# A change to a kernel

A Trainium2 kernel in raw Bass. Each change is traced through the code before it is run; then its result is given, and at the end why.

## The inputs

From the reference program:

~~~python
D_MODEL = 1024
BATCH = 1
SEQ = 256
DEPTH = 2
N_MIXERS = 2
N_POOL_LAYERS = (DEPTH + 1) // 2
N_ATTN_LAYERS = DEPTH // 2
POOL_WINDOWS = (2, 4, 8, 16)
POOL_GROUPS = len(POOL_WINDOWS)
POOL_CH = D_MODEL // POOL_GROUPS
ATTN_PATTERNS = ((128, 1), (512, 4), (2048, 16))
N_ATTN_GROUPS = len(ATTN_PATTERNS)
HEAD_DIM = 64
N_HEADS = D_MODEL // HEAD_DIM
Q_BLOCK = 128
N_EXPERTS = 64
TOP_K = 8
N_EXPERT_GROUPS = 8
TOPK_GROUPS = 4
D_EXPERT = 256
D_SHARED = 256
ROUTED_SCALE = 2.5
EXPERT_ROWS = 256
ALPHA = (2 * DEPTH) ** 0.25
BETA = (8 * DEPTH) ** -0.25
LN_EPS = 1e-5
kernel_name = "hybrid_pool_dilated_attn_moe_deepnorm"
F32 = jnp.float32
_drawn_inputs = setup_inputs
def setup_inputs(seed: int = 0) -> dict:
    key = jax.random.key(seed)
    ks = jax.random.split(key, 22)
    D = D_MODEL
    def nrm(k, shape, std):
        return jax.random.normal(k, shape, F32) * std
    return {
        "x": nrm(ks[0], (BATCH, SEQ, D), 1.0),
        "c": nrm(ks[1], (BATCH, D), 1.0),
        "ada_w": nrm(ks[2], (DEPTH, D, 6 * D), 0.2 * D ** -0.5),
        "ada_b": nrm(ks[3], (DEPTH, 6 * D), 0.02),
        "pool_w_in": nrm(ks[4], (N_POOL_LAYERS, D, D), D ** -0.5),
        "pool_w_grp": nrm(ks[5], (N_POOL_LAYERS, POOL_GROUPS, POOL_CH, POOL_CH), POOL_CH ** -0.5),
        "pool_scale": 1.0 + nrm(ks[6], (N_POOL_LAYERS, D), 0.1),
        "pool_w_out": nrm(ks[7], (N_POOL_LAYERS, D, D), BETA * D ** -0.5),
        "attn_w_in": nrm(ks[8], (N_ATTN_LAYERS, D, N_ATTN_GROUPS * 3 * D), D ** -0.5),
        "attn_w_out": nrm(ks[9], (N_ATTN_LAYERS, D, D), BETA * D ** -0.5),
        "ln1_g": 1.0 + nrm(ks[10], (DEPTH, D), 0.05),
        "ln1_b": nrm(ks[11], (DEPTH, D), 0.02),
        "router_w": nrm(ks[12], (DEPTH, D, N_EXPERTS), D ** -0.5),
        "router_b": nrm(ks[13], (DEPTH, N_EXPERTS), 0.01),
        "exp_w_gu": nrm(ks[14], (DEPTH, N_EXPERTS, D, 2 * D_EXPERT), D ** -0.5),
        "exp_w_down": nrm(ks[15], (DEPTH, N_EXPERTS, D_EXPERT, D), BETA * D_EXPERT ** -0.5),
        "sh_w_gu": nrm(ks[16], (DEPTH, D, 2 * D_SHARED), D ** -0.5),
        "sh_w_down": nrm(ks[17], (DEPTH, D_SHARED, D), BETA * D_SHARED ** -0.5),
        "ln2_g": 1.0 + nrm(ks[18], (DEPTH, D), 0.05),
        "ln2_b": nrm(ks[19], (DEPTH, D), 0.02),
    }
def setup_inputs(seed=0):
    import zlib
    import numpy as np
    out = dict(_drawn_inputs(seed))
    spreads = {}
    factors = {}
    for name, (base, spread) in spreads.items():
        noise = np.random.default_rng([zlib.crc32(name.encode()), seed]).standard_normal(out[name].shape)
        drawn = base * np.exp(spread * noise) if base else spread * noise
        out[name] = __import__('jax').numpy.asarray(drawn.astype(out[name].dtype))
    for name, factor in factors.items():
        out[name] = (out[name] * factor).astype(out[name].dtype)
    return out
~~~

## The kernel

This version passes the check below. Parts that the changes do not touch are left out, as marked.

~~~python
import math
from contextlib import ExitStack
import numpy as np
import concourse.bass as bass
from concourse import mybir
F32 = mybir.dt.float32
F32R = mybir.dt.float32r
BF16 = mybir.dt.bfloat16
I32 = mybir.dt.int32
ALU = mybir.AluOpType
ACT = mybir.ActivationFunctionType
AX = mybir.AxisListType
P = 128
D = 1024
KD = D // P
T = 256
TT = T // P
LAYERS = 2
MODS = 6
# ... lines 20 to 25 left out
HD = 64
HEADS = 16
HB = 4
BATCHES = HEADS // HB
BCOL = HB * HD
E = 64
# ... lines 32 to 34 left out
HID = 256
KH = HID // P
# ... lines 37 to 45 left out
HALF = 512
# ... lines 47 to 49 left out
C_ID, C_TRI, C_SLOT, C_LOW = 0, 128, 256, 320
C_SEL, C_ONE = 384, 385
C_WORDS = 386
COL_COND, COL_POOL, COL_BIAS, COL_NORM = 0, 8, 16, 80
COL_WORDS = 128
ADA_SLICES = 2 * MODS * LAYERS
# ... lines 56 to 89 left out
        self.engine, self.sem, self.n = engine, sem, 0
# ... lines 91 to 96 left out
def build(nc, a, out):
    ctx = ExitStack()
    with ctx:
# ... lines 100 to 109 left out
        hT = sb("h_transposed", [P, KD, T])
        lnp = sb("norm_gain_bias", [P, 2, D])
        cst = sb("constants", [P, C_WORDS])
        cbf = sb("constants_bf16", [P, 2 * P], BF16)
        ident2 = sb("identity_twice", [P, E])
        acc = sb("modulation_sums", [P, 2, HALF])
        cols = sb("columns", [P, COL_WORDS])
        scale = sb("h_scale", [P, 4, KD])
        shiftc = sb("h_shift", [P, 4, KD])
        unused = sb("unused", [P, 1])
# ... lines 120 to 124 left out
        mv = sb("mean_variance", [P, TT, 2])
        rstd = sb("inverse_deviation", [P, TT])
        shift = sb("norm_shift", [P, TT])
        score = sb("router_scores", [P, TT, E])
        sel = sb("router_selection", [P, TT, E])
        mask = sb("expert_mask", [P, TT, E])
        maskb = sb("expert_mask_bf16", [P, TT, E], BF16)
# ... lines 132 to 149 left out
        PS = ctx.enter_context(nc.psum_tensor("psum", [P, 8, HALF], F32))
        ident = cst[:, C_ID:C_ID + P]
        trib, onesb = (cbf[:, n * P:(n + 1) * P] for n in range(2))
        BGU, BD, BG = 4, 5, 7
        def phase(name, byte, shape, dt=F32):
            return nc.alloc_sbuf_tensor_at(name, shape, dt, offset=arena + 4 * UNITS * UNIT + byte)
        def in_route(name, n, shape, dt=F32):
            return nc.alloc_sbuf_tensor_at(name, shape, dt, offset=at_route + 4 * TT * E * n)
        selm = in_route("selection_masked", 0, [P, TT, E])
        lgT = in_route("logits_T", 0, [P, T])
        rep = in_route("selection_replaced", 1, [P, TT, E])
# ... lines 161 to 163 left out
        idw = in_route("identity_and_weights", 0, [P, 2, TT, P + 2 * OCT], F32R)
        def in_weights(name, unit, shape, dt=F32, byte=0):
            return nc.alloc_sbuf_tensor_at(name, shape, dt, offset=arena + 4 * UNIT * unit + byte)
        XgT = [slots0, phase("slots_of_tokens1", 0, [P, KD, OCT * SLOTS])]
        at_hT = arena + 4 * (UNITS * UNIT + 12288 + TT * D + 2 * D + KD * OCT * SLOTS)
        tmp = phase("residual_or_h", 0, [P, TT, D])
        hsh = phase("shared_hidden", 8192, [P, TT, HID])
        HTs = phase("shared_hidden_T", 10240, [P, KH, T])
        sgs = phase("shared_gate", 10240, [P, TT, HID])
        rw = phase("router_weights", 12288, [P, KD, E])
        hfs = phase("h_parts", 16384, [P, 2, TT, KD, P], F32R)
        yw = phase("slot_rows", 32768, [P, 2, D], F32R)
        hx = phase("hidden", 40960, [P, HID])
        sg = phase("gate", 41984, [P, HID])
        HT = phase("hidden_T", 43008, [P, KH, P])
        PT = phase("slots_T", 44032, [P, T], F32R)
        Pm = [phase("slot_matrix0", 45056, [P, TT, OCT * SLOTS], F32R),
              nc.alloc_sbuf_tensor_at("slot_matrix1", [P, TT, OCT * SLOTS], F32R, offset=at_hT + 4096)]
        zT = phase("window_means_T", 0, [P, KD, T])
        u = phase("pool_in", 16384, [P, TT, D])
        y1T = phase("pool_mixed_T", 24576, [P, KD, T])
        more_sums = phase("more_modulation_sums", 8192, [P, 2, HALF])
        w_grp = phase("pool_group_weights", 32768, [P, 4, 2, 2 * P])
# ... lines 187 to 225 left out
        def gu_w(s):
            return units(3 * s, 2).rearrange("p (k n) -> p k n", k=KD)
        def dn_w(s):
            return units(3 * s + 2, 1).rearrange("p (k n) -> p k n", k=KH)
# ... lines 230 to 236 left out
        ada_in = {u0: sem(f"ada_in{u0}") for u0 in (0, 2, 4, 6, "S", "X")}
        ada_mm, ada_copied, ada_acc = sem("ada_mm"), sem("ada_copied"), sem("ada_accumulated")
        sum_mm, sum_read, gate_in = sem("ada_sum_mm"), sem("ada_sum_read"), [sem(f"gate_bias_in{i}") for i in range(2)]
# ... lines 240 to 242 left out
        hT_act, hT_dve = sem("hT_act"), sem("hT_dve")
# ... lines 244 to 248 left out
        y_ready = sem("mixer_or_experts_ready")
        y_read = sem("y_read")
        var_ready, dev_ready, stat_ready, norm_ready = sem("var_ready"), sem("dev_ready"), sem("stat_ready"), sem("norm_ready")
        x_ready = [sem(f"x_ready{t}") for t in range(TT)]
        lnp_in, rw_in, rb_in = sem("lnp_in"), sem("rw_in"), sem("rb_in")
        hi_ready, lo_ready = sem("hi_ready"), sem("lo_ready")
        logits_T_mm, logits_T = sem("logits_T_mm"), sem("logits_T")
        logits_mm, sig_ready, mask_ready, rank_mm, sel_used = (sem(n) for n in ("logits_mm", "sig_ready", "mask_ready", "rank_mm", "sel_used"))
        waves_ready = sem("waves_ready")
        sh_gu, sh_silu, sh_h, sh_T, sh_HT, sh_dn = (sem(n) for n in ("sh_gu", "sh_silu", "sh_h", "sh_T", "sh_HT", "sh_dn"))
        shw_in = sem("shared_in")
# ... lines 260 to 292 left out
        def proj_of_head(h):
            hb, hh = h // HB, h % HB
            if hb >= BATCHES - 2:
                before, after = ([0, 1], [2]) if hh == 0 else ([3, 4], [5]) if hh == 1 else ([6, 7], [8])
                if h >= HEADS - HB - 1:
# ... lines 298 to 301 left out
        def scores_late(h):
            return h % HB == HB - 1 and h // HB < BATCHES - 2
        def out_of_head(h):
            return {HEADS - 5: (0, 1), HEADS - 4: (2, 3), HEADS - 3: (4, 5), HEADS - 2: (6,)}.get(h, ())
# ... lines 306 to 318 stand in the diff
            return ((0, 2), (4, 5))[half][t]
        def z_bank(g):
            return (1, 3, 0, 2)[g]
        def y1_bank(g):
# ... lines 323 to 334 left out
        def gain(engine, ops, step, n, tiles=range(TT)):
# ... lines 336 to 338 left out
            if n in (0, 2):
                engine.wait_ge(hi_ready, TT * (n // 2 + 1))
                engine.wait_ge(lo_ready, TT * (n // 2 + 1))
            for t in tiles:
                engine.wait_ge(norm_ready, TT * n + t + 1)
# ... lines 344 to 348 left out
        def slice_lower(ops, n):
            ops.tensor_tensor(wr[n % 3][:, 1], slice_w(n), wr[n % 3][:, 0].bitcast(F32), ALU.subtract).then_inc(w_lo, 1)
        @block.sync
        def _(sp):
# ... lines 353 to 358 left out
            sp.dma_start(cst[:, :], a["consts"]).then_inc(const_in, 16)
# ... lines 360 to 383 left out
            def shared(L):
                sp.dma_start(gu_w(3), a["sh_w_gu"][L].rearrange("(p k) n -> p k n", k=KD)).then_inc(shw_in, 16)
                sp.dma_start(dn_w(3), a["sh_w_down"][L].rearrange("(p k) n -> p k n", k=KH)).then_inc(shw_in, 16)
            def experts(L):
# ... lines 388 to 390 left out
                def load_gu(e, s):
                    sp.dma_start(gu_w(s), gu_all[:, e]).then_inc(lo.gu_in[s], 16)
                def load_dn(e, s):
                    sp.dma_start(dn_w(s), dn_all[:, e]).then_inc(lo.dn_in[s], 16)
                for e in range(3):
                    if L == 0:
                        sp.wait_ge(ada_acc, (3, 4, 5)[e])
                        if e == 2:
                            sp.wait_ge(ada_acc, 6)
                            load_ada(11)
                            sp.wait_ge(y_ready, 2 * TT)
# ... lines 402 to 404 left out
                sp.wait_ge(sh_gu, TT * (L + 1))
                load_gu(3, 3)
                sp.wait_ge(sh_dn, L + 1)
                load_dn(3, 3)
                def load_quad(first, pairs_before):
                    for n in range(2):
# ... lines 411 to 414 left out
                        for i in range(2):
                            sp.dma_start(gu_w(2 * n + i), gu_all[:, bass.ds(srcs[i], 1)].rearrange("p e k n -> p (e k) n")).then_inc(lo.gu_in[2 * n + i], 16)
                        sp.wait_ge(lo.dn_mm, halves)
                        for i in range(2):
                            sp.dma_start(dn_w(2 * n + i), dn_all[:, bass.ds(srcs[i], 1)].rearrange("p e k n -> p (e k) n")).then_inc(lo.dn_in[2 * n + i], 16)
# ... lines 420 to 453 left out
            sp.wait_ge(y_ready, 4 * TT)
# ... lines 455 to 464 left out
            sp.wait_ge(o_ready, HEADS)
            shared(1)
            sp.wait_ge(y_ready, 6 * TT)
# ... lines 468 to 473 left out
        def _(pool):
# ... lines 475 to 480 left out
            def load_router(L):
                pool.dma_start(rw[:, :, :], a["router_w"][L].rearrange("(p k) e -> p k e", k=KD)).then_inc(rw_in, 16)
            def load_router_bias(L):
                pool.dma_start(rb[:, :], a["router_b"][L][None, :].broadcast_to([P, E])).then_inc(rb_in, 16)
            def load_gate(L, i):
                row = (2, 5)[i]
                pool.dma_start(gate[:, i, :], a["ada_b"][L][None, row * D:(row + 1) * D].broadcast_to([P, D])).then_inc(gate_in[i], 16)
            pool.wait_ge(ada_mm, 3)
            for i in range(2):
                load_gate(0, i)
# ... lines 491 to 500 stand in the diff
                    pool.wait_ge(sh_silu, TT * L + t + 1)
                    G.tensor_tensor(hsh[:, t], hsh[:, t], sgs[:, t], ALU.mult).then_inc(sh_h, 1)
            def first_values(L):
                lo = loops[L]
# ... lines 505 to 514 stand in the diff
            gain(pool, G, step, 0)
            load_norm(1)
            pool.wait_ge(y_read, 2 * TT)
            load_gate(1, 0)
            pool.wait_ge(sel_used, 1)
            load_router_bias(1)
            pool.wait_ge(y_read, 4 * TT)
            load_gate(1, 1)
            pool.wait_ge(proj_copied, 1)
            gain(pool, G, step, 1)
# ... lines 525 to 531 stand in the diff
            gain(pool, G, step, 2)
            load_norm(3)
            gain(pool, G, step, 3, (0,))
        @block.scalar
        def _(act):
            copy = nc.scalar.copy
            act.wait_ge(cols_in, 16)
            nc.scalar.activation(csil[:, :], cols[:, COL_COND:COL_COND + KD], ACT.Silu).then_inc(cond_ready, 1)
            def ada_copy(n):
# ... lines 541 to 543 left out
                copy(sums(n), PS[:, sum_bank(n), :]).then_inc(ada_copied, 1)
            def modulated(m, t, half, mms):
                act.wait_ge(hT_mm, mms)
                for k in range(4 * half, 4 * half + 4):
                    last = nc.scalar.activation(hT[:, k, t * P:(t + 1) * P], hT_chunk(m, t, k), ACT.Identity,
                                                bias=shiftc[:, m, k:k + 1], scale=scale[:, m, k:k + 1])
                last.then_inc(hT_act, 1)
            ada_copy(0)
            ada_copy(1)
            for half in range(2):
                act.wait_ge(sum_read, 2 * half + 2)
# ... lines 555 to 558 left out
            for half in range(2):
                for t in range(TT):
                    act.wait_ge(u_mm, 2 * half + t + 1)
                    copy(u[:, t, half * HALF:(half + 1) * HALF], PS[:, u_bank(half, t), :]).then_inc(u_act, 1)
            for g in range(4):
                act.wait_ge(z_mm, g + 1)
                copy(zT[:, 2 * g:2 * g + 2, :], PS[:, z_bank(g), :].rearrange("p (k t) -> p k t", k=2)).then_inc(z_act, 1)
            for k in range(KD):
                act.wait_ge(y1_mm, k // 2 + 1)
                nc.scalar.activation(y1T[:, k, :], PS[:, y1_bank(k // 2), (k % 2) * T:(k % 2 + 1) * T], ACT.Copy,
                                     scale=cols[:, COL_POOL + k:COL_POOL + k + 1]).then_inc(y1_act, 1)
            def load_sqrt():
# ... lines 571 to 581 stand in the diff
                def slots_act(b, k, bank):
                    return nc.scalar.activation(XgT[b][:, k, :], PS[:, bank, :], ACT.Identity,
# ... lines 584 to 612 stand in the diff
                nw = act.value_load(waves[0:1, 0:1], min_val=1, max_val=T // SLOTS)
                with act.Fori(0, nw) as w:
                    with act.Fori(0, NO // 2) as g:
                        for i in range(8):
                            n = (w * (NO // 2) + g) * 8 + i
                            act.wait_ge(lo.gu_mm, n + 1)
                            nc.scalar.activation(sg[:, :], PS[:, BGU, 0:HID], ACT.Silu).then_inc(lo.silu, 1)
                            act.wait_ge(lo.tr, n + 1)
                            copy(HT[:, :, :], PS[:, BD, 0:KH * P].rearrange("p (k s) -> p k s", k=KH)).then_inc(lo.HT, 1)
                            act.wait_ge(lo.fill, n * 2 + 10)
                            slots_act(1 - i // 4, 2 * (i % 4) + 1, BGU).then_inc(lo.copy_act, 1)
                            act.wait_ge(lo.PT, n + 2)
                            for half in range(2):
                                act.wait_ge(lo.dn_mm, n * 2 + (half + 1))
                                nc.scalar.activation(yw[:, 0, half * HALF:(half + 1) * HALF], PS[:, BD + half, :], ACT.Copy,
                                                     scale=wslot[:, 0:1]).then_inc(lo.yh, 1)
            moe(0)
            def slice_high(n):
                if n < SLICES:
# ... lines 632 to 634 left out
                    copy(wr[n % 3][:, 0], slice_w(n)).then_inc(w_hi, 1)
# ... lines 636 to 643 left out
            act.wait_ge(sum_read, 16)
            for t in range(TT):
                act.wait_ge(hT_mm, 8 + 2 * t + 1)
                for k in range(4):
                    last = nc.scalar.activation(tmp[:, t, k * P:(k + 1) * P], hT_chunk(2, t, k), ACT.Identity,
                                                bias=shiftc[:, 2, k:k + 1], scale=scale[:, 2, k:k + 1])
# ... lines 650 to 652 left out
                for half in range(2):
                    ks = slice(4 * half, 4 * half + 4)
                    copy(tokens_in(hThi, ks, t), tokens_out(t, ks)).then_inc(hT_act, 1)
            slice_high(1)
            slice_high(2)
            def projected(n):
                hb, j = n // 9, n % 9
                act.wait_ge(proj_mm, n + 1)
                nc.scalar.activation(qkv[:, hb % 2, j // 3, j % 3], PS[:, 6 + n % 2, :], ACT.Copy,
                                     scale=HD ** -0.5 if j % 3 == 0 else 1.0).then_inc(proj_copied, 1)
# ... lines 663 to 666 left out
            def mixed_high(b):
                act.wait_ge(o_ready, HB * (b + 1))
                copy(hThi[:, 2 * b:2 * b + 2], mixedT[:, 2 * b:2 * b + 2]).then_inc(hT_act, 1)
            def softmax(h):
# ... lines 671 to 675 left out
                for j in range(2):
                    nc.scalar.activation(sp_[:, j], sp_[:, j], ACT.Copy, scale=zinv[:, j:j + 1]).then_inc(p_ready, 1)
# ... lines 678 to 680 left out
            for h in range(HEADS):
# ... lines 682 to 685 left out
                copy(pT[:, 0], PS[:, 2, :]).then_inc(pT_act, 1)
# ... lines 687 to 694 left out
                if h >= HEADS - HB:
                    act.wait_ge(o_mm, h + 1)
                    copy(o_in(hThi, h), o_out()).then_inc(hT_act, 1)
# ... lines 698 to 703 left out
        def _(dve):
            step = Steps(dve, dve_steps)
            V = nc.vector
            copy = V.tensor_copy
            dve.wait_ge(cond_ready, 1)
            copy(crep[:, :, :], csil[:, :, None].broadcast_to([P, KD, 32])).then_inc(ident_ready, 1)
# ... lines 710 to 712 left out
            V.memset(onesb, 1.0).then_inc(ident_ready, 1)
# ... lines 714 to 728 left out
            def ada_final(n):
# ... lines 730 to 741 left out
                bias = cols[:, at:at + 4]
# ... lines 743 to 759 left out
            def modulated(m, t, half, mms):
                dve.wait_ge(hT_mm, mms)
                for k in range(4 * half, 4 * half + 4):
                    last = V.tensor_scalar(hT[:, k, t * P:(t + 1) * P], hT_chunk(m, t, k), scale[:, m, k:k + 1], shiftc[:, m, k:k + 1],
                                           ALU.mult, ALU.add)
                last.then_inc(hT_dve, 1)
# ... lines 766 to 793 left out
            def deviation(n, t):
# ... lines 795 to 797 left out
                V.scalar_tensor_tensor(shift[:, t:t + 1], mv[:, t, 0:1], -1.0, rstd[:, t:t + 1], ALU.mult, ALU.mult).then_inc(stat_ready, 1)
            def norm(n):
                dve.wait_ge(sum_read, (6, 12, 18, 24)[n])
                if n:
                    for t in range(TT):
                        dve.wait_ge(x_ready[t], n)
                residual(n, 0, 0)
                residual(n, 0, 1)
                variance(n, 0)
                if n == 0:
                    deviation(n, 0)
                    ada_final(6)
                    ada_final(7)
                    residual(n, 1, 0)
                else:
                    residual(n, 1, 0)
                    deviation(n, 0)
                residual(n, 1, 1)
                variance(n, 1)
                if n == 0:
                    ada_final(8)
                    ada_final(9)
                deviation(n, 1)
            def route(L):
                dve.wait_ge(rb_in, 16 * (L + 1))
                dve.wait_ge(sig_ready, L + 1)
                V.tensor_tensor(sel[:, :, :], score[:, :, :], bc_t(rb[:, :]), ALU.add).then_inc(sel_used, 1)
# ... lines 825 to 862 left out
                copy(maskb[:, :, :], mask[:, :, :]).then_inc(mask_ready, 1)
# ... lines 864 to 882 left out
                dve.wait_ge(rank_mm, L + 1)
# ... lines 884 to 895 left out
                V.tensor_scalar(waves[:, 1:2], more[:, :], float(E // 2), -1.0, ALU.mult, ALU.add)
                V.tensor_scalar(waves[:, 2:3], more[:, :], float(E), -2.0, ALU.mult, ALU.add)
                copy(waves[:, 0:1], more[:, :]).then_inc(waves_ready, 1)
                dve.wait_ge(waves_ready, L + 1)
            def slot_matrix(lo, b, first):
                r = rank[:, :, bass.ds(first, OCT)] if not isinstance(first, int) else rank[:, :, first:first + OCT]
                w = w2x[:, :, bass.ds(first, OCT), :] if not isinstance(first, int) else w2x[:, :, first:first + OCT, :]
                V.tensor_tensor(Pm[b][:, :, :].rearrange("p t (e s) -> p t e s", e=OCT), r[:, :, :, None].broadcast_to([P, TT, OCT, SLOTS]),
                                cst[:, C_SLOT:C_SLOT + SLOTS][:, None, None, :].broadcast_to([P, TT, OCT, SLOTS]), ALU.is_equal)
                copy(idw[:, b, :, P:].rearrange("p t (e i) -> p t e i", i=2), w.bitcast(F32)).then_inc(lo.P, 1)
            def moe(L):
                lo = loops[L]
# ... lines 908 to 916 stand in the diff
                slot_matrix(lo, 0, 0)
                dve.wait_ge(sh_gu, TT * (L + 1))
                slot_matrix(lo, 1, OCT)
                V.memset(negmax[:, :], 0.0).then_inc(lo.h, 1)
# ... lines 921 to 923 left out
                nw = dve.value_load(waves[0:1, 0:1], min_val=1, max_val=T // SLOTS)
                with dve.Fori(0, nw) as w:
                    with dve.Fori(0, NO // 2) as g:
                        for i in range(8):
                            n = (w * (NO // 2) + g) * 8 + i
                            dve.wait_ge(lo.silu, n + 1)
                            V.tensor_tensor(hx[:, :], sg[:, :], PS[:, BGU, HID:2 * HID], ALU.mult).then_inc(lo.h, 1)
# ... lines 931 to 940 left out
                            for half in range(2):
                                dve.wait_ge(lo.yh, n * 2 + (half + 1))
                                c = slice(half * HALF, (half + 1) * HALF)
                                V.scalar_tensor_tensor(yw[:, 1, c], PS[:, BD + half, :], wslot[:, 0:1], yw[:, 0, c].bitcast(F32),
                                                       ALU.mult, ALU.subtract).then_inc(lo.yl, 1)
# ... lines 946 to 960 left out
            dve.wait_ge(sum_read, 16)
            for t in range(TT):
# ... lines 963 to 967 left out
                for half in range(2):
                    ks = slice(4 * half, 4 * half + 4)
                    dve.wait_ge(hT_act, 5 + 2 * t + half)
                    V.tensor_tensor(tokens_in(hTlo, ks, t), tokens_out(t, ks), tokens_in(hThi, ks, t).bitcast(F32), ALU.subtract).then_inc(hT_dve, 1)
# ... lines 972 to 995 left out
            def mixed_low(b):
                dve.wait_ge(hT_act, 8 + b + 1)
                two = slice(2 * b, 2 * b + 2)
                V.tensor_tensor(hTlo[:, two], mixedT[:, two], hThi[:, two].bitcast(F32), ALU.subtract).then_inc(hT_dve, 1)
            head_scores(0)
            softmax_inverse(0)
            for h in range(HEADS):
                before, after = proj_of_head(h)
                early = h < HEADS - 1 and not scores_late(h)
                if early:
                    head_scores(h + 1)
                if (n := sum_of_head(h)) is not None:
                    ada_final(n)
                dve.wait_ge(t_mm, h + 1)
                copy(pT[:, 1], PS[:, 3, :]).then_inc(pT_dve, 1)
                if early:
# ... lines 1012 to 1018 stand in the diff
                dve.wait_ge(o_mm, h + 1)
                if h < HEADS - HB:
                    copy(o_in(mixedT, h), o_out()).then_inc(o_ready, 1)
                else:
                    dve.wait_ge(hT_act, h)
                    V.tensor_tensor(o_in(hTlo, h), o_out(), o_in(hThi, h).bitcast(F32), ALU.subtract).then_inc(o_ready, 1)
# ... lines 1025 to 1027 left out
                if h == HEADS - HB - 2:
                    for b in range(BATCHES - 2):
                        mixed_low(b)
                if h == HEADS - HB - 1:
                    mixed_low(BATCHES - 2)
                if h == HEADS - HB:
# ... lines 1034 to 1040 stand in the diff
            norm(3)
            gain(dve, V, step, 3, (1,))
        @block.tensor
        def _(pe):
            mm = nc.tensor.matmul
            def ada(n):
                pe.wait_ge(*loaded(n))
                if bank_read(n):
                    pe.wait_ge(sum_read, bank_read(n))
                for k in range(KD):
                    cg = 32 * (k % 4)
                    last = mm(PS[cg:cg + 32, sum_bank(n), :], crep[:, k, :], ada_w(n)[:, k, :], start=k < 4, stop=k >= 4, tile_position=(0, cg))
                last.then_inc(ada_mm, 1)
            def ada_sum(n):
# ... lines 1055 to 1059 left out
                if bank_read(n):
                    pe.wait_ge(sum_read, bank_read(n))
                one = cst[:, C_SEL:C_SEL + 1] if on_pe else cst[:, C_ONE:C_ONE + 1]
                if ada_slice[n][1] in (G1, G2):
                    mm(PS[:, sum_bank(n), :], one.broadcast_to([P, P]), sums(n), start=True, stop=True).then_inc(sum_mm, 1)
# ... lines 1065 to 1068 left out
            def transpose_h(m, t):
                if m:
                    pe.wait_ge(norm_ready, TT * (m - 1) + t + 1)
                for k in range(KD):
                    chunk = hT_chunk(m, t, k)
                    if m == 2:
                        chunk = chunk.rearrange("p (r i) -> p i r", r=4)
                    last = nc.tensor.transpose(chunk, x[:, t, k::KD], ident)
                    if k % 4 == 3:
                        last.then_inc(hT_mm, 1)
# ... lines 1079 to 1093 left out
            pe.wait_ge(hT_act, 1)
            pe.wait_ge(hT_dve, 1)
# ... lines 1096 to 1104 left out
            pe.wait_ge(hT_act, 2)
            pe.wait_ge(hT_dve, 2)
# ... lines 1107 to 1127 left out
            for t in range(TT):
                for half in range(2):
                    for k in range(KD):
# ... lines 1131 to 1133 left out
                        last = mm(PS[:, mixer_bank(0, t) + half, :], y1T[:, k, t * P:(t + 1) * P], w_out[:, k, half * HALF:(half + 1) * HALF],
                                  start=k == 0, stop=k == KD - 1)
                    last.then_inc(y_ready, 1)
                for n in (6 + 2 * t, 7 + 2 * t):
                    ada_sum(n)
# ... lines 1139 to 1176 stand in the diff
                            last = mm(PS[:, bank, :], hfs[:, s, t, k, :], Pm[b][:, t, :],
                                      start=s == 0 and t == 0, stop=s == 1 and t == TT - 1)
                    last.then_inc(lo.fill, 1)
                def scatter(done=None):
                    for t in range(TT):
                        for half in range(2):
                            for s in range(2):
                                last = mm(PS[:, 2 * t + half, :], PT[:, t * P:(t + 1) * P], yw[:, s, half * HALF:(half + 1) * HALF],
                                          start=False, stop=True, skip_group_check=True)
                            if done is not None:
                                last.then_inc(done, 1)
                pe.wait_ge(lo.P, 1)
                pe.wait_ge(lo_ready, TT * (L + 1))
                pe.wait_ge(sum_read, (12, 24)[L])
                for k in range(KD):
# ... lines 1192 to 1209 stand in the diff
                    with pe.Fori(0, NO // 2) as g:
                        it = w * (NO // 2) + g
                        for i in range(8):
                            n = it * 8 + i
                            ob, pair, ws = i // 4, i % 4, 2 * (i % 2)
                            slots = slice(pair * 2 * SLOTS, (pair + 1) * 2 * SLOTS)
# ... lines 1216 to 1272 left out
            def project(n):
# ... lines 1274 to 1276 left out
                if n == 0:
                    pe.wait_ge(sum_read, 16)
                    pe.wait_ge(hT_act, 7)
                    pe.wait_ge(hT_dve, 7)
                pe.wait_ge(w_lo, n + 1)
                w = wr[n % 3]
                for c in range(2):
                    for k in range(KD):
                        if n == 0 and c == 0 and k == 4:
                            pe.wait_ge(hT_act, 8)
                            pe.wait_ge(hT_dve, 8)
# ... lines 1288 to 1292 left out
            def out_project(c):
# ... lines 1294 to 1296 left out
                if c < 6:
                    pe.wait_ge(hT_act, 8 + q + 1)
                    pe.wait_ge(hT_dve, 8 + q + 1)
                else:
                    pe.wait_ge(o_ready, HEADS - HB + 2 * (c - 5))
                w = wr[n % 3][:, :, :, :].rearrange("p w k n -> p w (k n)").rearrange("p w (k n) -> p w k n", k=2)
                for t in range(TT):
                    for half in range(2):
# ... lines 1305 to 1307 left out
                        if c == KD - 1:
                            last.then_inc(y_ready, 1)
# ... lines 1310 to 1331 left out
            for h in range(HEADS):
# ... lines 1333 to 1363 left out
                for c in range(4):
                    for j in range(2):
                        col = (0, 1, it, it)[c] * BCOL + (2 * pair + j) * HD
                        v = qkv[:, hb % 2, (0, 0, 1, 2)[c], 2, col:col + HD]
                        last = mm(PS[j * HD:(j + 1) * HD, 2, 0:P], v, pT[:, j, c * P:(c + 1) * P], start=c == 0, stop=c == 3,
                                  tile_position=(0, j * HD))
# ... lines 1370 to 1397 left out
    for n, (g, b, L) in enumerate((("ln1_g", "ln1_b", 0), ("ln2_g", "ln2_b", 0), ("ln1_g", "ln1_b", 1))):
# ... lines 1399 to 1425 left out
~~~

## The check

Each version is built for the chip and then run in the instruction-level simulator with its race detector on. The run must end, and the outputs must be finite and agree with the reference within bounds. A version can fail by a data race, a semaphore race, a deadlock, NaN or inf, wrong values, a read of memory that it has not written, or a refusal by the build. The simulator fills memory that was never written with NaN and refuses most reads of bytes that still belong to an earlier tile.

## Change 1, to the kernel above

~~~diff
--- before.py
+++ after.py
@@ -306,13 +306,15 @@
         def place(h):
             return h // HB, h % HB // 2, h % 2
         def gemv_of_head(h):
-            return (18 + h // 2, h % 2) if h < 12 else None
+            return (18 + h // 2, h % 2) if h < 10 else (ADA_SLICES - 1, h % 2) if 12 <= h < 14 else None
         def sum_of_head(h):
-            return 17 + h // 2 if h % 2 == 0 and 2 <= h <= 10 else None
+            return (17 + h // 2 if h < 10 else 22) if h % 2 and 3 <= h <= 9 or h == 10 else None
         def mixer_bank(n, t):
             return ((4, 0), (0, 2), (6, 4), (0, 2))[n][t]
         def hT_bank(m, t):
-            return ((0, 2), (2, 4), (0, 2), (0, 2))[m][t]
+            return ((0, 2), (2, 4), (0, 2), (2, 0))[m][t]
+        def shared_bank(L, t):
+            return (0, 2)[L] + t
         def hT_chunk(m, t, k):
             return PS[:, hT_bank(m, t) + k // 4, k % 4 * P:(k % 4 + 1) * P]
         def u_bank(half, t):
@@ -491,10 +493,10 @@
             load_norm(0)
             load_router_bias(0)
             load_router(0)
-            def lower_h(L):
-                pool.wait_ge(y_ready, 2 * TT * (2 * L + 1))
+            def lower_h():
+                pool.wait_ge(y_ready, 2 * TT)
                 for t in range(TT):
-                    pool.wait_ge(hi_ready, TT * L + t + 1)
+                    pool.wait_ge(hi_ready, t + 1)
                     G.tensor_tensor(hfs[:, 1, t], x[:, t].rearrange("p (q k) -> p k q", k=KD), hfs[:, 0, t].bitcast(F32), ALU.subtract).then_inc(lo_ready, 1)
             def shared_hidden(L):
                 for t in range(TT):
@@ -505,10 +507,10 @@
                 if L == 0:
                     pool.wait_ge(ada_mm, 5)
                 else:
-                    pool.wait_ge(y_ready, 6 * TT)
+                    pool.wait_ge(norm_ready, TT * 2 + TT)
                 G.memset(yw[:, :, :].bitcast(F32), 0.0).then_inc(lo.yl, 1)
                 G.memset(PT[:, :].bitcast(F32), 0.0).then_inc(lo.PT, 1)
-            lower_h(0)
+            lower_h()
             first_values(0)
             shared_hidden(0)
             pool.wait_ge(loops[0].h, 3)
@@ -525,7 +527,6 @@
             load_norm(2)
             pool.wait_ge(o_ready, HEADS)
             load_router(1)
-            lower_h(1)
             first_values(1)
             shared_hidden(1)
             pool.wait_ge(loops[1].h, 3)
@@ -571,11 +572,15 @@
                 nc.scalar.activation(unused[:, :], cst[:, C_ONE:C_ONE + 1], ACT.Sqrt)
             def norm(n, tiles=range(TT)):
                 for t in tiles:
-                    act.wait_ge(var_ready, TT * n + t + 1)
-                    nc.scalar.activation(rstd[:, t:t + 1], mv[:, t, 1:2], ACT.Sqrt).then_inc(dev_ready, 1)
-                    act.wait_ge(stat_ready, TT * n + t + 1)
-                    nc.scalar.activation(x[:, t, :], tmp[:, t, :], ACT.Identity, bias=shift[:, t:t + 1],
-                                         scale=rstd[:, t:t + 1]).then_inc(norm_ready, 1)
+                    deviation_root(n, t)
+                    normalised(n, t)
+            def deviation_root(n, t):
+                act.wait_ge(var_ready, TT * n + t + 1)
+                nc.scalar.activation(rstd[:, t:t + 1], mv[:, t, 1:2], ACT.Sqrt).then_inc(dev_ready, 1)
+            def normalised(n, t):
+                act.wait_ge(stat_ready, TT * n + t + 1)
+                nc.scalar.activation(x[:, t, :], tmp[:, t, :], ACT.Identity, bias=shift[:, t:t + 1],
+                                     scale=rstd[:, t:t + 1]).then_inc(norm_ready, 1)
             def moe(L):
                 lo = loops[L]
                 m = 2 * L + 1
@@ -584,29 +589,52 @@
                                                 bias=shiftc[:, m, k:k + 1], scale=scale[:, m, k:k + 1])
                 def high(t):
                     copy(hfs[:, 0, t], x[:, t].rearrange("p (q k) -> p k q", k=KD)).then_inc(hi_ready, 1)
+                def shared_parts(t):
+                    act.wait_ge(sh_gu, TT * L + t + 1)
+                    copy(hsh[:, t], PS[:, shared_bank(L, t), HID:2 * HID])
+                    nc.scalar.activation(sgs[:, t], PS[:, shared_bank(L, t), 0:HID], ACT.Silu).then_inc(sh_silu, 1)
+                def shared_T(t):
+                    act.wait_ge(sh_T, TT * L + t + 1)
+                    copy(HTs[:, :, t * P:(t + 1) * P], PS[:, 2, :].rearrange("p (k t) -> p k t", k=KH)[:, :, t * P:(t + 1) * P]).then_inc(sh_HT, 1)
+                def sigmoid():
+                    act.wait_ge(logits_mm, L + 1)
+                    nc.scalar.activation(score[:, :, :], PS[:, BGU, T:T + TT * E].rearrange("p (t e) -> p t e", t=TT), ACT.Sigmoid).then_inc(sig_ready, 1)
                 load_sqrt()
-                norm(2 * L, (0,))
-                act.wait_ge(norm_ready, TT * 2 * L + 1)
-                high(0)
-                norm(2 * L, (1,))
-                act.wait_ge(sum_read, (10, 24)[L])
-                for t in range(TT):
-                    modulated(m, t, 0, 4 * m + 2 * t + 1)
                 if L == 0:
+                    norm(0, (0,))
+                    act.wait_ge(norm_ready, 1)
+                    high(0)
+                    norm(0, (1,))
+                    act.wait_ge(sum_read, 10)
+                    for t in range(TT):
+                        modulated(m, t, 0, 4 * m + 2 * t + 1)
                     ada_copy(10)
                     ada_copy(11)
-                act.wait_ge(norm_ready, TT * 2 * L + 2)
-                high(1)
-                act.wait_ge(logits_mm, L + 1)
-                nc.scalar.activation(score[:, :, :], PS[:, BGU, T:T + TT * E].rearrange("p (t e) -> p t e", t=TT), ACT.Sigmoid).then_inc(sig_ready, 1)
-                for t in range(TT):
-                    act.wait_ge(sh_gu, TT * L + t + 1)
-                    copy(hsh[:, t], PS[:, t, HID:2 * HID])
-                    nc.scalar.activation(sgs[:, t], PS[:, t, 0:HID], ACT.Silu).then_inc(sh_silu, 1)
+                    act.wait_ge(norm_ready, 2)
+                    high(1)
+                    sigmoid()
+                    for t in range(TT):
+                        shared_parts(t)
+                else:
+                    norm(2, (0,))
+                    deviation_root(2, 1)
+                    act.wait_ge(sum_read, 24)
+                    modulated(m, 0, 0, 4 * m + 1)
+                    normalised(2, 1)
+                    act.wait_ge(norm_ready, TT * 2 + 2)
+                    high(0)
+                    high(1)
+                    shared_parts(0)
+                    modulated(m, 1, 0, 4 * m + 3)
+                    sigmoid()
+                    nc.scalar.activation(unused[:, :], cst[:, C_ONE:C_ONE + 1], ACT.Silu)
+                    shared_T(0)
+                    shared_parts(1)
+                    shared_T(1)
                 for k in (1, 3, 5, 7):
-                    if k == 7:
-                        act.wait_ge(sh_T, L + 1)
-                        copy(HTs[:, :, :], PS[:, 2, :].rearrange("p (k t) -> p k t", k=KH)).then_inc(sh_HT, 1)
+                    if k == 7 and L == 0:
+                        for t in range(TT):
+                            shared_T(t)
                     act.wait_ge(lo.fill, k + 1)
                     slots_act(0, k, FIRST[k % 4]).then_inc(lo.copy_act, 1)
                 act.wait_ge(waves_ready, L + 1)
@@ -908,9 +936,15 @@
                 m = 2 * L + 1
                 def slots_dve(b, k, bank):
                     return V.tensor_scalar(XgT[b][:, k, :], PS[:, bank, :], scale[:, m, k:k + 1], shiftc[:, m, k:k + 1], ALU.mult, ALU.add)
+                def lower_h(t):
+                    dve.wait_ge(hi_ready, TT * L + t + 1)
+                    V.tensor_tensor(hfs[:, 1, t], x[:, t].rearrange("p (q k) -> p k q", k=KD), hfs[:, 0, t].bitcast(F32), ALU.subtract).then_inc(lo_ready, 1)
                 dve.wait_ge(sum_read, (10, 24)[L])
-                for t in range(TT):
-                    modulated(m, t, 1, 4 * m + 2 * t + 2)
+                modulated(m, 0, 1, 4 * m + 2)
+                if L == 1:
+                    for t in range(TT):
+                        lower_h(t)
+                modulated(m, 1, 1, 4 * m + 4)
                 dve.wait_ge(logits_T_mm, L + 1)
                 copy(lgT[:, :], PS[:, BGU, 0:T]).then_inc(logits_T, 1)
                 route(L)
@@ -1012,7 +1046,7 @@
                     softmax_inverse(h + 1)
                 for n in before:
                     slice_low(n + 3)
-                if h == HEADS - HB - 1:
+                if h >= HEADS - HB and gemv_of_head(h) is not None:
                     gemv(*gemv_of_head(h))
                 if h == HEADS - 2:
                     ada_final(ADA_SLICES - 1)
@@ -1034,7 +1068,7 @@
                     slice_low(SLICES - 1)
                 for n in after:
                     slice_low(n + 3)
-                if gemv_of_head(h) is not None and h != HEADS - HB - 1:
+                if gemv_of_head(h) is not None and h < HEADS - HB:
                     gemv(*gemv_of_head(h))
             norm(2)
             moe(1)
@@ -1139,38 +1173,67 @@
             def moe(L):
                 lo = loops[L]
                 m = 2 * L + 1
+                def router():
+                    pe.wait_ge(hT_act, (4, 17)[L])
+                    pe.wait_ge(hT_dve, (4, 13)[L])
+                    pe.wait_ge(rw_in, 16 * (L + 1))
+                    for k in range(KD):
+                        r = slice(k % 2 * E, (k % 2 + 1) * E)
+                        last = mm(PS[r, BGU, 0:T], rw[:, k, :], hT[:, k, :], start=k < 2, stop=k >= KD - 2, tile_position=(0, k % 2 * E))
+                    last.then_inc(logits_T_mm, 1)
+                    pe.wait_ge(logits_T, L + 1)
+                    for t in range(TT):
+                        last = mm(PS[:, BGU, T + t * E:T + (t + 1) * E], lgT[:, t * P:(t + 1) * P], ident2[:, :], start=True, stop=True)
+                    last.then_inc(logits_mm, 1)
+                def shared_up(t):
+                    pe.wait_ge(shw_in, 32 * (L + 1))
+                    for k in range(KD):
+                        last = mm(PS[:, shared_bank(L, t), :], hT[:, k, t * P:(t + 1) * P], gu_w(3)[:, k, :], start=k == 0, stop=k == KD - 1)
+                    last.then_inc(sh_gu, 1)
+                def ranks():
+                    pe.wait_ge(mask_ready, L + 1)
+                    mm(PS[:, BGU, 0:E], trib, maskb[:, 0], start=True, stop=True)
+                    mm(PS[:, BGU, E:2 * E], onesb, maskb[:, 0], start=True, stop=False)
+                    mm(PS[:, BGU, E:2 * E], trib, maskb[:, 1], start=False, stop=True)
+                    mm(PS[:, BGU, 2 * E:3 * E], onesb, maskb[:, 0], start=True, stop=False)
+                    mm(PS[:, BGU, 2 * E:3 * E], onesb, maskb[:, 1], start=False, stop=True).then_inc(rank_mm, 1)
+                def shared_transposes(t):
+                    pe.wait_ge(sh_h, TT * L + t + 1)
+                    for k in range(KH):
+                        last = nc.tensor.transpose(PS[:, 2, k * T + t * P:k * T + (t + 1) * P], hsh[:, t, k::KH], ident)
+                    last.then_inc(sh_T, 1)
+                def shared_down(t, half):
+                    if half == 0:
+                        pe.wait_ge(sh_HT, TT * L + (TT if L == 0 else t + 1))
+                    for k in range(KH):
+                        last = mm(PS[:, 2 * t + half, :], HTs[:, k, t * P:(t + 1) * P], dn_w(3)[:, k, half * HALF:(half + 1) * HALF],
+                                  start=k == 0, stop=k == KH - 1, skip_group_check=True)
+                    if t == TT - 1 and half == 1:
+                        last.then_inc(sh_dn, 1)
                 transpose_h(m, 0)
                 if L == 0:
                     ada(10)
-                transpose_h(m, 1)
-                if L == 0:
+                    transpose_h(m, 1)
                     ada(11)
-                pe.wait_ge(hT_act, (4, 17)[L])
-                pe.wait_ge(hT_dve, (4, 13)[L])
-                pe.wait_ge(rw_in, 16 * (L + 1))
-                for k in range(KD):
-                    r = slice(k % 2 * E, (k % 2 + 1) * E)
-                    last = mm(PS[r, BGU, 0:T], rw[:, k, :], hT[:, k, :], start=k < 2, stop=k >= KD - 2, tile_position=(0, k % 2 * E))
-                last.then_inc(logits_T_mm, 1)
-                pe.wait_ge(logits_T, L + 1)
-                for t in range(TT):
-                    last = mm(PS[:, BGU, T + t * E:T + (t + 1) * E], lgT[:, t * P:(t + 1) * P], ident2[:, :], start=True, stop=True)
-                last.then_inc(logits_mm, 1)
-                if L == 0:
+                    router()
                     ada_sum(10)
                     ada_sum(11)
-                pe.wait_ge(shw_in, 32 * (L + 1))
-                for t in range(TT):
-                    for k in range(KD):
-                        last = mm(PS[:, t, :], hT[:, k, t * P:(t + 1) * P], gu_w(3)[:, k, :], start=k == 0, stop=k == KD - 1)
-                    last.then_inc(sh_gu, 1)
-                    if t == 0:
-                        pe.wait_ge(mask_ready, L + 1)
-                        mm(PS[:, BGU, 0:E], trib, maskb[:, 0], start=True, stop=True)
-                        mm(PS[:, BGU, E:2 * E], onesb, maskb[:, 0], start=True, stop=False)
-                        mm(PS[:, BGU, E:2 * E], trib, maskb[:, 1], start=False, stop=True)
-                        mm(PS[:, BGU, 2 * E:3 * E], onesb, maskb[:, 0], start=True, stop=False)
-                        mm(PS[:, BGU, 2 * E:3 * E], onesb, maskb[:, 1], start=False, stop=True).then_inc(rank_mm, 1)
+                    shared_up(0)
+                    ranks()
+                    shared_up(1)
+                else:
+                    pe.wait_ge(hT_act, 16)
+                    pe.wait_ge(hT_dve, 12)
+                    shared_up(0)
+                    transpose_h(m, 1)
+                    router()
+                    shared_transposes(0)
+                    shared_up(1)
+                    ranks()
+                    for half in range(2):
+                        shared_down(0, half)
+                    shared_transposes(1)
+                    shared_down(1, 0)
                 def gather(b, k, bank):
                     for s in range(2):
                         for t in range(TT):
@@ -1192,18 +1255,14 @@
                     if k >= 4:
                         pe.wait_ge((lo.copy_dve, lo.copy_act)[k % 2], (k - 2) // 2)
                     gather(0, k, FIRST[k % 4])
-                pe.wait_ge(sh_h, TT * (L + 1))
-                for k in range(KH):
+                if L == 0:
                     for t in range(TT):
-                        last = nc.tensor.transpose(PS[:, 2, k * T + t * P:k * T + (t + 1) * P], hsh[:, t, k::KH], ident)
-                last.then_inc(sh_T, 1)
-                pe.wait_ge(sh_HT, L + 1)
-                for t in range(TT):
-                    for half in range(2):
-                        for k in range(KH):
-                            last = mm(PS[:, 2 * t + half, :], HTs[:, k, t * P:(t + 1) * P], dn_w(3)[:, k, half * HALF:(half + 1) * HALF],
-                                      start=k == 0, stop=k == KH - 1, skip_group_check=True)
-                last.then_inc(sh_dn, 1)
+                        shared_transposes(t)
+                    for t in range(TT):
+                        for half in range(2):
+                            shared_down(t, half)
+                else:
+                    shared_down(1, 1)
                 pe.wait_ge(waves_ready, L + 1)
                 nw = pe.value_load(waves[0:1, 0:1], min_val=1, max_val=T // SLOTS)
                 with pe.Fori(0, nw) as w:
~~~

### Trace

1. Diff, in order.
- Lines 306–318: `gemv_of_head` moves slice 23 to heads 12 and 13; `sum_of_head` gives 18, 19, 20, 21 at heads 3, 5, 7, 9 and 22 at head 10. `hT_bank(3, t)` becomes (2, 0). New `shared_bank`: (0, 1) for L=0, (2, 3) for L=1.
- Pool: `lower_h` runs for layer 0 only; `first_values(1)` waits on `norm_ready` 6.
- ACT: `norm` is split into `deviation_root` and `normalised`. New order for L=1, with `shared_parts(t)`, `shared_T(t)`, `sigmoid`. Touches hsh, sgs, HTs, sh_silu, sh_HT, hi_ready.
- DVE: `lower_h(t)` for L=1 between the two `modulated` calls; gemv placement.
- PE: moe prologue cut into helpers, reordered for L=1; sh_T now counts TT per layer, sh_HT too.

2. Modulation slices. gemv(18,0/1) at heads 0 and 1, sum at 3; gemv(20) starts at the end of head 4, after `ada_final(18)` at head 3; gemv(22) at heads 8 and 9 follows `ada_final(20)` at head 7, and its own sum is at head 10. Slice 23 has gemv at 12 and 13 and `ada_final(23)` at 14. With two accumulator slots this fits. The load of slice 23 and the PE line for its sum are left out.

3. hT counts. hT_act before moe(1): 2+2+4 for m=0..2, then 3 from `mixed_high` and 4 from the last heads, so 15. After tile 0 it is 16, after tile 1 it is 17. hT_dve: 8+3=11, then 12 and 13. PE waits 16/12 before `shared_up(0)` and 17/13 in `router()`, which agrees. hT_mm begins at 12: ACT waits 13 and 15, DVE 14 and 16, equal to the increments of `transpose_h(3,0)` and `(3,1)`.

4. Does the split norm stall? ACT: root(0), normalised(0), root(1) (var_ready 6), then `modulated(3,0)`, then `normalised(2,1)` on stat_ready 6. DVE issues all of norm(2) before moe(1), so stat_ready reaches 6 without ACT's later work. PE `transpose_h(3,0)` needs only norm_ready 5. DVE `lower_h` needs hi_ready 3 and 4, which ACT gives after norm_ready 6 and before waiting on `sh_gu`. No cycle.

5. lo_ready is now raised by Pool twice and by DVE twice. DVE's come after norm(2), long after PE passed its wait for 2 in layer 0. PE and the gain wait for 4 in layer 1. The counts are met by ordered increments.

6. `first_values(1)` waits norm_ready 6: that follows the second tile's residual on DVE, which reads the mixer banks after all 12 y_ready. The yw and PT bytes are therefore free of PE's attention reads. hfs part 1, written by DVE, stands behind the same chain.

7. PSUM in L=1. `shared_up(0)` writes bank 2 after ACT read it (hT_act 16). `transpose_h(3,1)` uses banks 0, 1. `shared_transposes(0)` writes bank 2 after sh_h 3, which follows sh_silu 3 and both ACT reads of bank 2. `shared_up(1)` writes bank 3 after hT_dve 12. `shared_down(0,·)` writes 0, 1 after 17/13. `shared_transposes(1)` rewrites bank 2 after `sh_HT` 3, ACT's read, was waited for. The banks hold up.

8. Now SBUF for the shared expert. The layouts are
`HTs = phase("shared_hidden_T", 10240, [P, KH, T])`
`sgs = phase("shared_gate", 10240, [P, TT, HID])`.
Both are 2*256*4 = 2048 bytes, both at byte 10240. Question: does any sgs write now fall inside the life of an HTs value? Relative to 10240:
- sgs[:,0] is 0–1024; sgs[:,1] is 1024–2048.
- HTs[:, :, 0:128] is 0–512 (k=0) and 1024–1536 (k=1).
- HTs[:, :, 128:256] is 512–1024 and 1536–2048.

9. Before the change both gates were written and consumed by Pool (sh_h at TT*(L+1)) before the transposes, so HTs came strictly after sgs. In the new L=1 order ACT runs `shared_parts(0)`, ..., `shared_T(0)`, `shared_parts(1)`, `shared_T(1)`. By hand:
- `shared_parts(0)`, sh_gu 3: writes sgs 0–1024.
- Pool reads it, sh_h 3. PE `shared_transposes(0)`, sh_T 3.
- `shared_T(0)`: writes HTs 0–512 and 1024–1536, raises sh_HT to 3.
- `shared_parts(1)`, after sh_gu 4: `nc.scalar.activation(sgs[:, t], ...)` with t=1 writes 1024–2048, so it covers 1024–1536, which holds HTs[:,1,0:128].

10. Is PE's read of those bytes finished by then? PE order: `shared_transposes(0)`, `shared_up(1)` (sh_gu 4), `ranks()`, `shared_down(0, 0)`, `shared_down(0, 1)`. `shared_down(0,0)` waits `sh_HT` at TT*1+0+1 = 3 and reads `HTs[:, k, 0:P]` for k=0, 1. ACT's gate write waits only for sh_gu 4, which PE gives before that read. Nothing makes ACT wait for the read.

11. Could PE's read be ordered after ACT's write instead? sh_HT 3 is attached to the copy before `shared_parts(1)`. `ranks()` waits mask_ready 2, from DVE's route, which needs sig_ready; `sigmoid()` stands earlier on ACT. The sh_silu raised by the gate goes to Pool and returns as sh_h 4, first waited for by PE in `shared_transposes(1)`, after both halves of `shared_down(0)`. So no edge exists either way: an ACT write and a PE read of bytes 1024–1536 are unordered.

12. The consequence in value: `ranks()` waits for DVE's long selection, so on a usual schedule the gate of tile 1 lands first and tile 0's down projection uses SiLU values for k=1. Finite, wrong. The race is present on every schedule, though, and needs no particular timing.

13. Remaining places. `shared_T(1)` writes 512–1024 and 1536–2048 after Pool read sgs[:,1] (sh_h 4, sh_T 4), and `shared_down(1,·)` waits sh_HT 4. Layer 0 keeps `shared_parts` for both tiles before any `shared_T`, and waits sh_HT 2 for each, so it is clean. `slot_matrix(lo, 1, OCT)` over hT still waits sh_gu 4. `shared_down(1,1)` into bank 3 comes after the first gathers, whose FIRST banks are left out.

14. Weighing: the deadlock, count and bank checks come out consistent on the printed lines. The one fault is the aliasing of sgs[:,1] with HTs[:,1,0:128] in layer 1. The same bytes would also give wrong numbers, but the unordered pair itself should be reported first by the race detector. Forecast: a data race in SBUF between the ACT SiLU of tile 1 and PE's down projection of tile 0.

Verdict before the run: it fails with a data race (chance of passing: 4 in 100).

### Result

The version failed with a data race.

~~~text
PsumBankConflict: PSUM bank conflict (core 0): Activation READ(psum) and the earlier PE WRITE(psum) both use PSUM bank 2, partitions 0-31, and nothing orders them: the earlier instruction is PE instruction #279 and engine Activation is only synchronized with PE instructions through #277.
Prior Instruction I-3647 :  PE Matmult out=[dt.float32@psum_set+1408:[[4096, 128], [1, 128]]] in=[dt.float32@constants_set:[[386, 128], [1, 128]], dt.float32@shared_hidden_58_set+257:[[512, 128], [2, 128]]] start_tensor_calc=True stop_tensor_calc=True is_transpose=True tile_size=(128, 128) tile_position=(0, 0)  update:S[sh_T]++1
Current Instruction I-822 : ACT TensorCopy wait:S[sh_T]>=1 out=[dt.float32@shared_hidden_T_59_set:[[512, 128], [256, 2], [1, 128]]] in=[dt.float32@psum_set+1024:[[4096, 128], [256, 2], [1, 128]]]  update:S[sh_HT]++1
~~~

## Trying a fix

The prior instruction is PE's transpose of tile 1, k=1 (`psum_set+1408` = 1024+256+128), and the current one is ACT's `shared_T(0)` in layer 0. Both are in bank 2. Layer 0 issues both `shared_transposes` back to back, but the new `act.wait_ge(sh_T, TT * L + t + 1)` waits for one only; disjoint columns do not help. Step 13 called this clean. The copy must wait for both tiles, as before.

Step 9's overwrite still stands in layer 1. There, running `shared_parts(1)` first and then waiting for Pool's `sh_h` 4 lets each gate be used before HTs covers it.

Formerly `sh_HT` also followed ACT's fills 1, 3, 5. Layer 1's now precedes them, so `shared_down(1, 1)` likely lacks that order if FIRST[1] is bank 3; `copy_act` 3 restores it.

~~~diff
--- before.py
+++ after.py
@@ -595,5 +595,5 @@
                     nc.scalar.activation(sgs[:, t], PS[:, shared_bank(L, t), 0:HID], ACT.Silu).then_inc(sh_silu, 1)
                 def shared_T(t):
-                    act.wait_ge(sh_T, TT * L + t + 1)
+                    act.wait_ge(sh_T, TT * L + (TT if L == 0 else t + 1))
                     copy(HTs[:, :, t * P:(t + 1) * P], PS[:, 2, :].rearrange("p (k t) -> p k t", k=KH)[:, :, t * P:(t + 1) * P]).then_inc(sh_HT, 1)
                 def sigmoid():
@@ -629,6 +629,7 @@
                     sigmoid()
                     nc.scalar.activation(unused[:, :], cst[:, C_ONE:C_ONE + 1], ACT.Silu)
+                    shared_parts(1)
+                    act.wait_ge(sh_h, TT * L + TT)
                     shared_T(0)
-                    shared_parts(1)
                     shared_T(1)
                 for k in (1, 3, 5, 7):
@@ -1263,4 +1264,5 @@
                             shared_down(t, half)
                 else:
+                    pe.wait_ge(lo.copy_act, 3)
                     shared_down(1, 1)
                 pe.wait_ge(waves_ready, L + 1)
~~~

Layer 0's copies then start after both transposes. In layer 1 both gates are read before HTs is written. PE raises `sh_gu` 4 before it waits for `sh_HT` 3, and Pool's `sh_h` 4 needs only ACT's gate, so no cycle arises. `copy_act` 3 needs only fills that PE has already issued. The remaining risk is a fault in left-out lines, such as the load of slice 23 or a bank in FIRST, which the first stop hid. A pass is likelier than not. Chance of passing: 77 in 100.

The patched version passed the check.

The pass bears out the bank cause in layer 0, which the first hunk cures. No run reported the shared bytes in layer 1 or tested their hunk alone, and no chip ran it. `copy_act` 3 guesses at FIRST and may be surplus order. In layer 1 tile 0's `HTs` copy now stands behind tile 1's gate and Pool's product for that tile. "`sh_h` 4 needs only ACT's gate" leaves out Pool's `first_values(1)`, which waits `norm_ready` 6; ACT raises that before either gate, so there is still no cycle.

## Why change 1 failed

The deciding rule is one of banks. The Trainium skill's PSUM page says that two engines that access one bank and 32-partition quadrant at the same time collide, whatever the address. The earlier kernel was protected because PE raised `sh_T` once, after all four transposes, and ACT waited `L + 1`.

The unordered pair matters on a chip too: that page reports `PSUM_COLLISION` and wrong data for colliding reads.

The trace in hindsight. The forecast named a race, but by a wrong cause. Steps 8 to 12 decided it on `sgs[:, 1]` against `HTs[:, 1, 0:128]` in layer 1. That unordered pair follows from the printed lines, but no message confirms it. The patched version orders it: ACT writes both gates and waits for Pool's products before its first copy into `HTs`.

Step 13, "waits sh_HT 2 for each, so it is clean", is false: that wait guards PE's down projection, not ACT's read of bank 2. The step also missed the shared bytes in layer 0: `sh_T` 1 follows only `sh_h` 1, so on the printed lines nothing orders ACT's copy into `HTs[:, 1, 0:128]` after Pool's read of `sgs[:, 1]`. No message reports that pair. In the patched version the wait for `sh_T` 2, which follows `sh_h` 2, orders it too.

Step 14, "bank checks come out consistent" and "The one fault", is false: the bank pair comes earlier, in layer 0.

Step 7 checked banks for layer 1 only. The two slots of step 2 are printed in the shape of `acc`, but which slot a slice takes rests on left-out lines.

To carry over. When one semaphore increment after several PE writes is split into one per tile, check for every layer that the read of one tile and the next tile's write into the same PSUM bank and quadrant are ordered, even where the columns are disjoint. Either the write waits for the reader, or the reader waits for the last write.
